# A change to a kernel

A Trainium2 kernel in Tile for eight cores. Each change is traced through the code before it is run; then its result is given, and at the end why.

## The inputs

From the reference program:

~~~python
D_MODEL = 1024
BATCH = 1
SEQ = 512
DEPTH = 2
CHUNK = 64
D_MIX = D_MODEL
N_Q_HEADS = 8
N_KV_HEADS = 2
HEAD_DIM = 64
D_ATTN = N_Q_HEADS * HEAD_DIM
D_KV = N_KV_HEADS * HEAD_DIM
WINDOW = 128
WINDOW_CHUNKS = WINDOW // CHUNK
D_CONV = D_MIX // 4
CONV_WIDTH = 31
D_SC = D_MIX // 4
SC_WIDTH = 3
N_IN = D_ATTN + 2 * D_KV + 2 * D_CONV + 3 * D_SC
D_FF = 2816
RMS_EPS = 1e-6
LN_EPS = 1e-5
NEG_INF = -1e30
kernel_name = "hybrid_conformer_shortconv_swa_sink_encoder"
_drawn_inputs = setup_float32
def setup_float32(seed: int = 0) -> dict:
    key = jax.random.key(0)
    ks = jax.random.split(key, 16)
    nrm = jax.random.normal
    f32 = jnp.float32
    x = nrm(ks[0], (BATCH, SEQ, D_MODEL), f32)
    g_norm = 1.0 + 0.02 * nrm(ks[1], (DEPTH, 3, D_MODEL), f32)
    w_ff_gate = nrm(ks[2], (DEPTH, 2, D_MODEL, D_FF), f32) * D_MODEL ** -0.5
    w_ff_up = nrm(ks[3], (DEPTH, 2, D_MODEL, D_FF), f32) * D_MODEL ** -0.5
    w_ff_down = nrm(ks[4], (DEPTH, 2, D_FF, D_MODEL), f32) * D_FF ** -0.5
    w_in = nrm(ks[5], (DEPTH, D_MODEL, N_IN), f32) * D_MODEL ** -0.5
    w_dw31 = nrm(ks[6], (DEPTH, CONV_WIDTH, D_CONV), f32) * CONV_WIDTH ** -0.5
    b_dw31 = 0.02 * nrm(ks[7], (DEPTH, D_CONV), f32)
    g_ln_conv = 1.0 + 0.02 * nrm(ks[8], (DEPTH, D_CONV), f32)
    b_ln_conv = 0.02 * nrm(ks[9], (DEPTH, D_CONV), f32)
    w_sc3 = nrm(ks[10], (DEPTH, SC_WIDTH, D_SC), f32) * SC_WIDTH ** -0.5
    sinks = 0.5 * nrm(ks[11], (DEPTH, N_Q_HEADS), f32)
    g_grp = 1.0 + 0.02 * nrm(ks[12], (DEPTH, D_MIX), f32)
    w_out = nrm(ks[13], (DEPTH, D_MIX, D_MODEL), f32) * D_MIX ** -0.5
    g_final = 1.0 + 0.02 * nrm(ks[14], (D_MODEL,), f32)
    return {"x": x, "g_norm": g_norm, "w_ff_gate": w_ff_gate, "w_ff_up": w_ff_up,
            "w_ff_down": w_ff_down, "w_in": w_in, "w_dw31": w_dw31, "b_dw31": b_dw31,
            "g_ln_conv": g_ln_conv, "b_ln_conv": b_ln_conv, "w_sc3": w_sc3, "sinks": sinks,
            "g_grp": g_grp, "w_out": w_out, "g_final": g_final}
def setup_float32(seed=0):
    import zlib
    import numpy as np
    out = dict(_drawn_inputs(seed))
    spreads = {}
    factors = {'g_ln_conv': 4.74, 'b_ln_conv': 4.794, 'sinks': 8.0, 'g_grp': 2.827, 'g_final': 2.886}
    for name, (base, spread) in spreads.items():
        noise = np.random.default_rng([zlib.crc32(name.encode()), seed]).standard_normal(out[name].shape)
        drawn = base * np.exp(spread * noise) if base else spread * noise
        out[name] = __import__('jax').numpy.asarray(drawn.astype(out[name].dtype))
    for name, factor in factors.items():
        out[name] = (out[name] * factor).astype(out[name].dtype)
    return out
def setup_inputs():
    return {k: jnp.asarray(v).astype(jnp.bfloat16) for k, v in setup_float32(0).items()}
~~~

## The kernel

This version passes the check below. Lines that stand in the diff are not repeated here, as marked.

~~~python
# ... lines 1 to 4 stand in the diff
AL = mybir.AluOpType
AF = mybir.ActivationFunctionType
BF = mybir.dt.bfloat16
# ... lines 8 to 13 stand in the diff
def input_shard_spec():
    return {
        "w_ff_gate": (None, None, None, SH),
# ... lines 17 to 40 stand in the diff
        for n in (1024, 512, 256):
            ones[n] = cst.tile([128, 128], BF, name=f"ones{n}")
            pool.memset(ones[n][:], 1.0 / n)
        one1 = cst.tile([128, 128], BF, name="one1")
        pool.memset(one1[:], 1.0)
        maskt = cst.tile([128, 128], BF, name="maskt")
# ... lines 47 to 116 stand in the diff
            y = tmp.tile([P, n], F32, name="rs_y" + tag)
            a = tmp.tile([P, n], F32, name="rs_a" + tag)
            z = tmp.tile([P, n], F32, name="rs_z" + tag)
            dve.tensor_scalar(s[:], src, float(eps), None, op0=AL.add)
            dve.tensor_scalar(y[:].bitcast(U32), s[:].bitcast(U32), 1, 0x7FFFFFFF,
                              op0=AL.logical_shift_right, op1=AL.bitwise_xor)
            dve.scalar_tensor_tensor(a[:], y[:], RS_C * RS_C, y[:], op0=AL.mult, op1=AL.mult)
            dve.tensor_tensor(a[:], a[:], s[:], op=AL.mult)
            dve.scalar_tensor_tensor(z[:], a[:], 3.0, y[:], op0=AL.subtract, op1=AL.mult)
            dve.scalar_tensor_tensor(a[:], z[:], RS_C * RS_C * 0.25, z[:], op0=AL.mult, op1=AL.mult)
# ... lines 127 to 166 stand in the diff
                    for j in range(2):
                        pe.transpose(pt[:, k, 128 * j:128 * j + 128], xn[j][:, 128 * (4 * q + k):128 * (4 * q + k) + 128], ident[:])
                for k in range(4):
                    kk = 4 * q + k
                    o = hf[h][:, :, kk, :]
                    i = pt[:, k, :].rearrange("p (b t) -> p b t", t=32)
                    if k % 2:
# ... lines 174 to 234 stand in the diff
            hw = act_p.tile([128, 8, 128], BF, name="hw")
            hc = act_p.tile([128, 8, 64], BF, name="hc")
# ... lines 237 to 271 stand in the diff
                dve.tensor_reduce(mx[:, g:g + 1], pS[g][:], axis=AX.X, op=AL.max)
            ngm = tmp.tile([128, 2], F32, name="m_ngm")
            dve.scalar_tensor_tensor(ngm[:], mx[:], -0.125, nsk[:, l, :], op0=AL.mult, op1=AL.min)
            E = tmp.tile([128, 2, 128], BF, name="m_E")
            sme = tmp.tile([128, 2], F32, name="m_sum")
            eme = tmp.tile([128, 2], F32, name="m_es")
            for g in range(2):
                act.activation(E[:, g, :], pS[g][:], AF.Exp, bias=ngm[:, g:g + 1], scale=0.125, accum_out=sme[:, g:g + 1])
                act.activation(eme[:, g:g + 1], sk[:, l, g:g + 1], AF.Exp, bias=ngm[:, g:g + 1])
            den = tmp.tile([128, 2], F32, name="m_den")
            dve.tensor_tensor(den[:], sme[:], eme[:], op=AL.add)
            dve.reciprocal(den[:], den[:])
# ... lines 284 to 335 stand in the diff
            t2 = tmp.tile([128, 2, 32], F32, name="m_t2")
            act.activation(t2[:], zn[:], AF.Tanh)
            dve.scalar_tensor_tensor(y[:, 4:6, :], t2[:], 1.0, zn[:], op0=AL.add, op1=AL.mult)
            yq = tmp.tile([128, 8, 32], BF, name="m_yq")
# ... lines 340 to 389 stand in the diff
~~~

## The check

Each version is built for the chip and then run in the instruction-level simulator with its race detector on. The run must end, and the outputs must be finite and agree with the reference within bounds. A version can fail by a data race, a semaphore race, a deadlock, NaN or inf, wrong values, a read of memory that it has not written, or a refusal by the build. The simulator fills memory that was never written with NaN and refuses most reads of bytes that still belong to an earlier tile. Tile gives a tile its slot at its first write; tiles of one tag take their slots in the order in which the code first writes them, while other ready work may be reordered; a deadlock over slots is found when the kernel is built.

## Change 1, to the kernel above

~~~diff
--- before.py
+++ after.py
@@ -1,4 +1,5 @@
 import numpy as np
+from contextlib import ExitStack
 from concourse import mybir, bass
 from concourse.masks import make_identity
 G = [list(range(8))]
@@ -8,6 +9,7 @@
 F32 = mybir.dt.float32
 U32 = mybir.dt.uint32
 AX = mybir.AxisListType
+ET = mybir.EngineType
 SH = ("core_a", "core_b", "hbm")
 FJ = [128, 128, 96]
 RS_C = 1.8348540878271592e-20
@@ -17,24 +19,103 @@
         "w_ff_up": (None, None, None, SH),
         "w_ff_down": (None, None, SH, None),
     }
+class Plan:
+    def __init__(self):
+        self.pe = 0.0
+        self.dma = 0.0
+        self.pool = 4.0
+        self.have = {}
+        self.marks = {}
+        self.loads = []
+        self.pool_q = []
+    def mark(self, k):
+        self.marks[k] = self.marks.get(k, 0) + 1
+    def pump(self):
+        while self.loads and self.dma <= self.pe + 1.0 and self.loads[0][0]():
+            _, cost, key, emit = self.loads.pop(0)
+            emit()
+            self.dma = max(self.dma, self.pe) + cost
+            if key:
+                self.have[key] = self.dma + 2.0
+        while self.pool_q and self.pool <= self.pe and self.pool_q[0][0]():
+            _, cost, emit = self.pool_q.pop(0)
+            emit()
+            self.pool = max(self.pool, self.pe) + cost
+    def exchange(self, start):
+        self.dma = max(self.dma, start) + 1.46
+        return self.dma + 0.5
+    def run(self, streams):
+        ready = [0.0] * len(streams)
+        live = set(range(len(streams)))
+        while live:
+            self.pump()
+            now = [s for s in sorted(live) if ready[s] <= self.pe]
+            if now:
+                s = now[0]
+            else:
+                s = min(live, key=lambda i: (ready[i], i))
+                self.pe = ready[s]
+                self.pump()
+            try:
+                cost, until = next(streams[s])
+            except StopIteration:
+                live.discard(s)
+                continue
+            self.pe += cost
+            ready[s] = max(until, self.pe)
 def kernel(tc, ins, outs):
     nc = tc.nc
     out = outs[0]
     pid = nc.partition_id()
     pe, dve, act, pool = nc.tensor, nc.vector, nc.scalar, nc.gpsimd
+    plan = Plan()
+    last = {}
     table = np.zeros((8, 128), np.float32)
     table[0:2, 0:64] = -1e30
     mask_tab = nc.inline_tensor(table, name="masktab")
-    from contextlib import ExitStack
     with ExitStack() as es:
         cst = es.enter_context(tc.sbuf_pool(name="cst", bufs=1))
-        ffw = es.enter_context(tc.sbuf_pool(name="ffw", bufs=2))
-        mxw = es.enter_context(tc.sbuf_pool(name="mxw", bufs=1))
         act_p = es.enter_context(tc.sbuf_pool(name="actp", bufs=2))
         tmp = es.enter_context(tc.sbuf_pool(name="tmp", bufs=2))
-        pg = es.enter_context(tc.psum_pool(name="pg", bufs=2))
-        pd = es.enter_context(tc.psum_pool(name="pd", bufs=2))
+        pf = es.enter_context(tc.psum_pool(name="pf", bufs=4))
         sm = es.enter_context(tc.psum_pool(name="sm", bufs=4))
+        wgs, wus, wds = ([cst.tile(sh, BF, name=f"{n}{i}") for i in range(2)]
+                         for n, sh in (("wg", [128, 8, 352]), ("wu", [128, 8, 352]), ("wd", [128, 3, 1024])))
+        stg = cst.tile([128, 4096], BF, name="stg")
+        xs = [stg[:, 1024 * i:1024 * i + 1024] for i in range(4)]
+        wqs = stg[:].rearrange("p (k c) -> p k c", c=512)
+        wq = cst.tile([128, 8, 512], BF, name="wq")
+        wr = cst.tile([128, 8, 1536], BF, name="wr")
+        wo = cst.tile([128, 8, 1024], BF, name="wo")
+        D = cst.tile([128, 68, 128], BF, name="D")
+        hb = [cst.tile([128, 10, 8, 32], BF, name=f"hb{h}") for h in range(2)]
+        hf = [cst.tile([128, 8, 8, 32], BF, name=f"hf{h}") for h in range(2)]
+        rv = [cst.tile([128, 8, 256], BF, name=f"rv{h}") for h in range(2)]
+        frt = cst.tile([64, 8, 1024], BF, name="frt")
+        fr = [frt[0:32], frt[32:64]]
+        xr = [cst.tile([128, 8, 32], F32, name=f"xr{h}") for h in range(2)]
+        for i in range(4):
+            nc.sync.dma_start(out=xs[i], in_=ins["x"][0, 128 * i:128 * i + 128, :])
+        xo = tmp.tile([64, 1024], BF, name="xo", bufs=1)
+        va = cst.tile([96, 128], BF, name="va")
+        vb = cst.tile([124, 128], BF, name="vb")
+        dq = nc.scalar.dma_start
+        dq(out=va[0:48, :], in_=ins["g_norm"].rearrange("l i (k p) -> (l i k) p", p=128))
+        for h in range(2):
+            dq(out=xo[32 * h:32 * h + 32, :], in_=ins["x"][0, bass.ds(256 * h + 32 * pid, 32), :])
+        dq(out=vb[:], in_=ins["w_dw31"].rearrange("l t (k p) -> (l t k) p", p=128))
+        dq(out=va[48:56, :], in_=ins["g_final"].rearrange("(k p) -> k p", p=128))
+        for l in range(2):
+            dq(out=va[56 + 8 * l:60 + 8 * l, :].rearrange("t (g d) -> t g d", g=2),
+               in_=ins["g_grp"][l, 0:512].rearrange("(g t d) -> t g d", g=2, d=64))
+            dq(out=va[60 + 8 * l:64 + 8 * l, :], in_=ins["g_grp"][l, 512:1024].rearrange("(k p) -> k p", p=128))
+        dq(out=va[72:76, :], in_=ins["b_dw31"].rearrange("l (k p) -> (l k) p", p=128))
+        dq(out=va[76:80, :], in_=ins["g_ln_conv"].rearrange("l (k p) -> (l k) p", p=128))
+        dq(out=va[80:84, :], in_=ins["b_ln_conv"].rearrange("l (k p) -> (l k) p", p=128))
+        dq(out=va[84:96, :], in_=ins["w_sc3"].rearrange("l t (k p) -> (l t k) p", p=128))
+        skb = cst.tile([128, 2, 2], BF, name="skb")
+        for t in range(4):
+            dq(out=skb[32 * t:32 * t + 32], in_=ins["sinks"].rearrange("l (g t) -> t l g", t=4)[t:t + 1].broadcast_to([32, 2, 2]))
         ident = cst.tile([128, 128], BF, name="ident")
         make_identity(nc, ident[:])
         ones = {}
@@ -47,70 +128,16 @@
         pool.memset(maskt[:], 0.0)
         for p0 in (0, 64):
             pool.dma_start(out=maskt[p0:p0 + 1, :], in_=mask_tab[bass.ds(pid, 1), :])
-        xst = mxw.tile([128, 4, 1024], BF, name="stg")
-        xs = [xst[:, i] for i in range(4)]
-        for i in range(4):
-            nc.sync.dma_start(out=xs[i], in_=ins["x"][0, 128 * i:128 * i + 128, :])
-        xo = tmp.tile([64, 1024], BF, name="xo", bufs=1)
-        def load_ff(l, i):
-            wg = ffw.tile([128, 8, 352], BF, name="wg")
-            wu = ffw.tile([128, 8, 352], BF, name="wu")
-            wd = ffw.tile([128, 3, 1024], BF, name="wd")
-            nc.sync.dma_start(out=wg[:], in_=ins["w_ff_gate"][l, i].rearrange("(k p) c -> p k c", p=128))
-            nc.sync.dma_start(out=wu[:], in_=ins["w_ff_up"][l, i].rearrange("(k p) c -> p k c", p=128))
-            nc.sync.dma_start(out=wd[:, 0:2], in_=ins["w_ff_down"][l, i, 0:256].rearrange("(k p) c -> p k c", p=128))
-            nc.sync.dma_start(out=wd[0:96, 2], in_=ins["w_ff_down"][l, i, 256:352])
-            return wg, wu, wd
-        def load_mix(l):
-            wqs = mxw.tile([128, 8, 512], BF, name="stg")
-            wq = mxw.tile([128, 8, 512], BF, name="wq")
-            wr = mxw.tile([128, 8, 1536], BF, name="wr")
-            wo = mxw.tile([128, 8, 1024], BF, name="wo")
-            nc.sync.dma_start(out=wqs[:], in_=ins["w_in"][l, :, 0:512].rearrange("(k p) c -> p k c", p=128))
-            for c in range(3):
-                nc.sync.dma_start(out=wr[:, :, 512 * c:512 * c + 512],
-                                  in_=ins["w_in"][l, :, 512 + 512 * c:1024 + 512 * c].rearrange("(k p) c -> p k c", p=128))
-            for g in range(2):
-                nc.sync.dma_start(out=wo[64 * g:64 * g + 64, 0:4, :],
-                                  in_=ins["w_out"][l, 256 * g:256 * g + 256, :].rearrange("(t d) c -> d t c", d=64))
-            nc.sync.dma_start(out=wo[:, 4:8, :], in_=ins["w_out"][l, 512:1024, :].rearrange("(k p) c -> p k c", p=128))
-            for k in range(8):
-                dve.tensor_copy(wq[:, k, :].rearrange("p (t g d) -> p g t d", g=2, d=64),
-                                wqs[:, k, :].rearrange("p (g t d) -> p g t d", g=2, d=64))
-            return wq, wr, wo
-        W = load_ff(0, 0)
-        va = cst.tile([96, 128], BF, name="va")
-        vb = cst.tile([124, 128], BF, name="vb")
-        dq = nc.scalar.dma_start
-        dq(out=va[0:48, :], in_=ins["g_norm"].rearrange("l i (k p) -> (l i k) p", p=128))
-        for h in range(2):
-            dq(out=xo[32 * h:32 * h + 32, :], in_=ins["x"][0, bass.ds(256 * h + 32 * pid, 32), :])
-        dq(out=va[48:56, :], in_=ins["g_final"].rearrange("(k p) -> k p", p=128))
-        for l in range(2):
-            dq(out=va[56 + 8 * l:60 + 8 * l, :].rearrange("t (g d) -> t g d", g=2),
-               in_=ins["g_grp"][l, 0:512].rearrange("(g t d) -> t g d", g=2, d=64))
-            dq(out=va[60 + 8 * l:64 + 8 * l, :], in_=ins["g_grp"][l, 512:1024].rearrange("(k p) -> k p", p=128))
-        dq(out=va[72:76, :], in_=ins["b_dw31"].rearrange("l (k p) -> (l k) p", p=128))
-        dq(out=va[76:80, :], in_=ins["g_ln_conv"].rearrange("l (k p) -> (l k) p", p=128))
-        dq(out=va[80:84, :], in_=ins["b_ln_conv"].rearrange("l (k p) -> (l k) p", p=128))
-        dq(out=va[84:96, :], in_=ins["w_sc3"].rearrange("l t (k p) -> (l t k) p", p=128))
-        dq(out=vb[:], in_=ins["w_dw31"].rearrange("l t (k p) -> (l t k) p", p=128))
-        skb = cst.tile([128, 2, 2], BF, name="skb")
-        for t in range(4):
-            dq(out=skb[32 * t:32 * t + 32], in_=ins["sinks"].rearrange("l (g t) -> t l g", t=4)[t:t + 1].broadcast_to([32, 2, 2]))
+        pool.memset(hb[0][:, 0:2], 0.0)
         cv = cst.tile([128, 224], F32, name="cv")
-        pst = sm.tile([128, 2, 128], BF, name="ps")
-        pe.transpose(pst[:, 0, 0:96], va[:], ident[0:96, 0:96])
-        pe.transpose(pst[:, 1, 0:124], vb[:], ident[0:124, 0:124])
-        dve.tensor_copy(cv[:, 0:96], pst[:, 0, 0:96])
-        dve.tensor_scalar(cv[:, 96:220], pst[:, 1, 0:124], 0.5, None, op0=AL.mult)
-        dve.tensor_scalar(cv[:, 76:84], cv[:, 76:84], 0.5, None, op0=AL.mult)
         nsk = cst.tile([128, 2, 2], F32, name="nsk")
-        dve.tensor_scalar(nsk[:], skb[:], -1.0, None, op0=AL.mult)
         sk = cst.tile([128, 2, 2], F32, name="sk")
-        dve.tensor_copy(sk[:], skb[:])
+        def mm(*a, **k):
+            last["pe"] = pe.matmul(*a, **k)
         def gcol(r, n=8):
             return cv[:, r:r + n]
+        def bc(ap, n):
+            return ap.unsqueeze(2).broadcast_to([ap.shape[0], ap.shape[1], n])
         def rsqrt4(src, eps, n, tag):
             P = src.shape[0]
             s = tmp.tile([P, n], F32, name="rs_s" + tag)
@@ -127,40 +154,110 @@
             dve.tensor_tensor(a[:], a[:], s[:], op=AL.mult)
             dve.scalar_tensor_tensor(y[:], a[:], 3.0, z[:], op0=AL.subtract, op1=AL.mult)
             return y, 0.25 * RS_C
-        def bc(ap, n):
-            return ap.unsqueeze(2).broadcast_to([ap.shape[0], ap.shape[1], n])
-        def norm_send(xr, grow, dst):
-            sq = tmp.tile([128, 8, 32], BF, name="n_sq")
-            act.activation(sq[:], xr[:], AF.Square)
-            xg = tmp.tile([128, 8, 32], F32, name="n_xg")
-            dve.tensor_tensor(xg[:], xr[:], bc(gcol(grow), 32), op=AL.mult)
-            ps = sm.tile([128, 32], F32, name="ps")
+        def mid(ap, n):
+            return ap.unsqueeze(1).broadcast_to([ap.shape[0], n, ap.shape[1]])
+        SYNC = mybir.DependencyInfo(mybir.DependencyClass.Sync, mybir.DependencyReason.DATA)
+        def load(dst, src):
+            def emit():
+                i = nc.sync.dma_start(out=dst, in_=src)
+                if "pe" in last:
+                    tc.add_manual_dep(i.ins, last["pe"].ins.name, SYNC, reason="pace")
+            return emit
+        def add_load(gate, cost, key, dst, src):
+            plan.loads.append((gate, cost, key, load(dst, src)))
+        def yes():
+            return True
+        def count(k, n=2):
+            return lambda: plan.marks.get(k, 0) >= n
+        def add_ff(l, i, gate):
+            s = (2 * l + i) % 2
+            for k in (0, 4):
+                for w, n in ((wgs, "w_ff_gate"), (wus, "w_ff_up")):
+                    add_load(gate, 1.15, f"gu{l}{i}", w[s][:, k:k + 4],
+                             ins[n][l, i, 128 * k:128 * k + 512].rearrange("(k p) c -> p k c", p=128))
+            for j in range(3):
+                add_load(gate, 0.75, f"dn{l}{i}", wds[s][0:FJ[j], j], ins["w_ff_down"][l, i, 128 * j:128 * j + FJ[j]])
+        def add_win(l, gate):
+            for k in (0, 4):
+                add_load(gate, 1.6, f"q{l}", wqs[:, k:k + 4],
+                         ins["w_in"][l, 128 * k:128 * k + 512, 0:512].rearrange("(k p) c -> p k c", p=128))
+            for c in range(6):
+                add_load(gate, 1.6, f"r{l}", wr[:, :, 256 * c:256 * c + 256],
+                         ins["w_in"][l, :, 512 + 256 * c:768 + 256 * c].rearrange("(k p) c -> p k c", p=128))
+        def add_wout(l, gate):
+            for g in range(2):
+                add_load(gate, 1.6, f"o{l}", wo[64 * g:64 * g + 64, 0:4, :],
+                         ins["w_out"][l, 256 * g:256 * g + 256, :].rearrange("(t d) c -> d t c", d=64))
+            for k in (4, 6):
+                add_load(gate, 1.6, f"o{l}", wo[:, k:k + 2, :],
+                         ins["w_out"][l, 128 * k:128 * k + 256, :].rearrange("(k p) c -> p k c", p=128))
+        def arrived(key):
+            return lambda: key in plan.have and plan.have[key] + 0.5 <= plan.pe
+        def both(a, b):
+            return lambda: a() and b()
+        def add_perm(l, gate):
+            def one(k):
+                def emit():
+                    pool.tensor_copy(wq[:, k, :].rearrange("p (t g d) -> p g t d", g=2, d=64),
+                                     wqs[:, k, :].rearrange("p (g t d) -> p g t d", g=2, d=64))
+                    if k == 7:
+                        plan.have[f"p{l}"] = plan.pool + 1.0
+                return emit
             for k in range(8):
-                pe.matmul(ps[:], ones[1024][:], sq[:, k, :], start=(k == 0), stop=(k == 7))
-            r, f = rsqrt4(ps[:], 1e-6, 32, "n")
-            dve.scalar_tensor_tensor(dst, xg[:], f, r[:].unsqueeze(1).broadcast_to([128, 8, 32]),
-                                     op0=AL.mult, op1=AL.mult)
-        hb = [cst.tile([128, 10, 8, 32], BF, name=f"hb{h}") for h in range(2)]
-        hf = [cst.tile([128, 8, 8, 32], BF, name=f"hf{h}") for h in range(2)]
-        rv = [cst.tile([128, 8, 256], BF, name=f"rv{h}") for h in range(2)]
-        frt = cst.tile([64, 8, 1024], BF, name="frt")
-        fr = [frt[0:32], frt[32:64]]
-        pool.memset(hb[0][:, 0:2], 0.0)
-        xr = [cst.tile([128, 8, 32], F32, name=f"xr{h}") for h in range(2)]
-        pso = sm.tile([128, 8, 64], BF, name="ps")
-        for k in range(8):
-            pe.transpose(pso[:, k, :], xo[:, 128 * k:128 * k + 128], ident[0:64, 0:64])
-        for h in range(2):
-            dve.tensor_copy(xr[h][:], pso[:, :, 32 * h:32 * h + 32])
-        for h in range(2):
+                plan.pool_q.append((gate, 1.07, one(k)))
+        def add_diag(l, gate):
+            def one(i):
+                w = cv[:, 96 + 62 * l + i:97 + 62 * l + i] if i < 62 else cv[:, 22 + 6 * l + i:23 + 6 * l + i]
+                def emit():
+                    pool.tensor_scalar(D[:, i, :], ident[:], w, None, op0=AL.mult)
+                    if i == 67:
+                        plan.have[f"D{l}"] = plan.pool + 0.5
+                return emit
+            for i in range(68):
+                plan.pool_q.append((gate, 0.3, one(i)))
+        add_ff(0, 0, yes)
+        add_win(0, count("pro"))
+        add_wout(0, count("pro"))
+        add_ff(0, 1, count("pro"))
+        add_ff(1, 0, count("ff00"))
+        add_win(1, count("proj0"))
+        add_wout(1, count("mix0"))
+        add_ff(1, 1, count("ff01"))
+        add_diag(0, yes)
+        add_perm(0, arrived("q0"))
+        add_diag(1, count("mix0"))
+        add_perm(1, arrived("q1"))
+        def need(*keys):
+            while any(k not in plan.have for k in keys):
+                yield 0.0, plan.pe + 0.5
+            yield 0.0, max(plan.have[k] for k in keys)
+        def vectors():
+            pst = sm.tile([128, 2, 128], BF, name="ps")
+            pe.transpose(pst[:, 0, 0:96], va[:], ident[0:96, 0:96])
+            pe.transpose(pst[:, 1, 0:124], vb[:], ident[0:124, 0:124])
+            dve.tensor_copy(cv[:, 0:96], pst[:, 0, 0:96])
+            dve.tensor_scalar(cv[:, 96:220], pst[:, 1, 0:124], 0.5, None, op0=AL.mult)
+            dve.tensor_scalar(cv[:, 76:84], cv[:, 76:84], 0.5, None, op0=AL.mult)
+            dve.tensor_scalar(nsk[:], skb[:], -1.0, None, op0=AL.mult)
+            dve.tensor_copy(sk[:], skb[:])
+        def own_x():
+            pso = sm.tile([128, 8, 64], BF, name="ps")
+            for k in range(8):
+                pe.transpose(pso[:, k, :], xo[:, 128 * k:128 * k + 128], ident[0:64, 0:64])
+            for h in range(2):
+                dve.tensor_copy(xr[h][:], pso[:, :, 32 * h:32 * h + 32])
+        def prologue(h):
             ss = tmp.tile([128, 2], F32, name="p_ss")
             xn = [xs[2 * h], xs[2 * h + 1]]
             junk = tmp.tile([128, 1024], BF, name="p_junk", bufs=1)
             for j in range(2):
-                act.activation(junk[:], xs[2 * h + j], AF.Square, scale=1.0 / 32, accum_out=ss[:, j:j + 1])
+                act.activation(junk[:], xn[j], AF.Square, scale=1.0 / 32, accum_out=ss[:, j:j + 1])
             r, f = rsqrt4(ss[:], 1e-6, 2, "p")
             for j in range(2):
-                dve.tensor_scalar(xn[j], xs[2 * h + j], r[:, j:j + 1], f, op0=AL.mult, op1=AL.mult)
+                dve.tensor_scalar(xn[j], xn[j], r[:, j:j + 1], f, op0=AL.mult, op1=AL.mult)
+            yield 0.0, 6.0 + h
+            if h == 0:
+                vectors()
             for q in range(2):
                 pt = sm.tile([128, 4, 256], BF, name="ps")
                 for k in range(4):
@@ -174,61 +271,75 @@
                         dve.tensor_scalar(o, i, cv[:, kk:kk + 1], None, op0=AL.mult)
                     else:
                         act.activation(o, i, AF.Copy, scale=cv[:, kk:kk + 1])
-        def ff(h, hT, W, cc, sem):
-            wg, wu, wd = W
+            if h == 1:
+                own_x()
+            plan.mark("pro")
+            yield 1.2, plan.pe + 1.2 + 1.0
+        def ff(l, i, h, cc, sem):
+            s = (2 * l + i) % 2
+            wg, wu, wd = wgs[s], wus[s], wds[s]
+            hT = hf[h]
+            yield from need(f"gu{l}{i}")
             aT = act_p.tile([128, 3, 256], BF, name="aT")
             for j in range(3):
                 M = FJ[j]
-                ps = pg.tile([128, 2, 256], F32, name="pgu")
+                ps = pf.tile([128, 2, 256], F32, name="pf")
                 for e, w in enumerate((wg, wu)):
                     for k in range(8):
-                        pe.matmul(ps[0:M, e, :].rearrange("p (b t) -> p b t", t=32), w[:, k, 128 * j:128 * j + M],
-                                  hT[:, :, k, :], start=(k == 0), stop=(k == 7))
+                        mm(ps[0:M, e, :].rearrange("p (b t) -> p b t", t=32), w[:, k, 128 * j:128 * j + M],
+                           hT[:, :, k, :], start=(k == 0), stop=(k == 7))
+                    if e == 0:
+                        yield 1.05, 0
                 th = tmp.tile([128, 256], F32, name="f_th")
                 t1 = tmp.tile([128, 256], F32, name="f_t1")
                 act.activation(th[0:M], ps[0:M, 0, :], AF.Tanh, scale=0.5)
                 dve.scalar_tensor_tensor(t1[0:M], th[0:M], 1.0, ps[0:M, 1, :], op0=AL.add, op1=AL.mult)
                 dve.tensor_tensor(aT[0:M, j, :], t1[0:M], ps[0:M, 0, :], op=AL.mult)
+                yield 1.05, (plan.pe + 1.05 + 1.5 if j == 2 else 0)
+            yield from need(f"dn{l}{i}")
             snd = act_p.tile([128, 8, 256], BF, name="snd")
             sv = snd[:].rearrange("p s (d t) -> p d s t", t=32)
             for d2 in range(4):
-                ps = pd.tile([128, 2, 256], F32, name="pdn")
+                ps = pf.tile([128, 2, 256], F32, name="pf")
                 for e in range(2):
                     dt = 2 * d2 + e
                     for j in range(3):
-                        pe.matmul(ps[:, e, :], wd[0:FJ[j], j, 128 * dt:128 * dt + 128], aT[0:FJ[j], j, :],
-                                  start=(j == 0), stop=(j == 2))
+                        mm(ps[:, e, :], wd[0:FJ[j], j, 128 * dt:128 * dt + 128], aT[0:FJ[j], j, :],
+                           start=(j == 0), stop=(j == 2))
                 for e in range(2):
                     act.activation(sv[:, 2 * d2 + e], ps[:, e, :].rearrange("p (s t) -> p s t", t=32), AF.Copy)
+                if d2 < 3:
+                    yield 0.8, 0
+            plan.mark(f"ff{l}{i}")
             n = cc.remote_dma_broadcast_einops(rv[h][:], snd[:], remote_sem=sem, rearrange="R P S F -> S P R F")
             cc.wait_inc(sem, n, acquire=[rv[h][:]])
-        def reduce_x(h):
+            yield 0.8, plan.exchange(plan.pe + 0.8 + 1.2)
             ps = sm.tile([128, 256], F32, name="ps")
             for r in range(8):
-                pe.matmul(ps[:], ident[:], rv[h][:, r, :], start=(r == 0), stop=(r == 7))
+                mm(ps[:], ident[:], rv[h][:, r, :], start=(r == 0), stop=(r == 7))
             dve.scalar_tensor_tensor(xr[h][:], ps[:].rearrange("p (d t) -> p d t", t=32), 0.25, xr[h][:],
                                      op0=AL.mult, op1=AL.add)
-        def gather(cc, sem, dst, dtile, src):
+            yield 1.0, 0
+        def norm(h, grow, dst):
+            sq = tmp.tile([128, 8, 32], BF, name="n_sq")
+            act.activation(sq[:], xr[h][:], AF.Square)
+            xg = tmp.tile([128, 8, 32], F32, name="n_xg")
+            dve.tensor_tensor(xg[:], xr[h][:], bc(gcol(grow), 32), op=AL.mult)
+            yield 0.0, plan.pe + 1.0
+            ps = sm.tile([128, 32], F32, name="ps")
+            for k in range(8):
+                mm(ps[:], ones[1024][:], sq[:, k, :], start=(k == 0), stop=(k == 7))
+            r, f = rsqrt4(ps[:], 1e-6, 32, "n")
+            dve.scalar_tensor_tensor(dst, xg[:], f, mid(r[:], 8), op0=AL.mult, op1=AL.mult)
+        def gather(cc, sem, dst, src):
             n = cc.remote_dma_broadcast_einops(dst, src, remote_sem=sem, repeat="R p f -> S p R f")
-            cc.wait_inc(sem, n, acquire=[dtile])
-        def norm_gather(h, grow, cc, sem, dst, dtile):
+            cc.wait_inc(sem, n, acquire=[dst])
+        def norm_gather(h, grow, cc, sem, dst):
             hs = act_p.tile([128, 256], BF, name="hs")
-            norm_send(xr[h], grow, hs[:].rearrange("p (d t) -> p d t", t=32))
-            gather(cc, sem, dst, dtile, hs[:])
-        def build_diag(l):
-            D = mxw.tile([128, 68, 128], BF, name="D")
-            for i in range(68):
-                if i < 62:
-                    w = cv[:, 96 + 62 * l + i:97 + 62 * l + i]
-                else:
-                    w = cv[:, 84 + 6 * l + i - 62:85 + 6 * l + i - 62]
-                if i % 3:
-                    act.activation(D[:, i, :], ident[:], AF.Copy, scale=w)
-                else:
-                    dve.tensor_scalar(D[:, i, :], ident[:], w, None, op0=AL.mult)
-            return D
-        def mix(l, h, MW, D):
-            wq, wr, wo = MW
+            yield from norm(h, grow, hs[:].rearrange("p (d t) -> p d t", t=32))
+            gather(cc, sem, dst, hs[:])
+            yield 0.25, plan.exchange(plan.pe + 0.25 + 2.8)
+        def mix(l, h):
             b = hb[h]
             if h == 1:
                 dve.tensor_copy(b[:, 0:2], hb[0][:, 8:10])
@@ -237,35 +348,36 @@
             key0 = nc.s_assert_within(pid & 6, 0, 6)
             dve.tensor_copy(hw[:].rearrange("p k (b t) -> p b k t", t=32), b[:, bass.ds(key0, 4)])
             act.activation(hc[:].rearrange("p k (b t) -> p b k t", t=32), b[:, bass.ds(1 + pid, 2)], AF.Copy)
+            yield 0.0, plan.pe + 0.9
+            yield from need(f"p{l}", f"r{l}")
             p1 = sm.tile([128, 256], F32, name="ps")
             for t in range(4):
                 for k in range(8):
-                    pe.matmul(p1[:, 32 * t:32 * t + 32], wq[:, k, 128 * t:128 * t + 128], hc[:, k, 32:64],
-                              start=(k == 0), stop=(k == 7))
+                    mm(p1[:, 32 * t:32 * t + 32], wq[:, k, 128 * t:128 * t + 128], hc[:, k, 32:64],
+                       start=(k == 0), stop=(k == 7))
             for k in range(8):
-                pe.matmul(p1[:, 128:256], wr[:, k, 0:128], hw[:, k, :], start=(k == 0), stop=(k == 7))
+                mm(p1[:, 128:256], wr[:, k, 0:128], hw[:, k, :], start=(k == 0), stop=(k == 7))
             qk = tmp.tile([128, 256], BF, name="m_qk")
             act.activation(qk[:], p1[:], AF.Copy)
-            p2 = sm.tile([128, 192], F32, name="ps")
-            for k in range(8):
-                pe.matmul(p2[:, 0:128], hw[:, k, :], wr[:, k, 128:256], start=(k == 0), stop=(k == 7))
-            for c in range(2):
+            yield 1.4, 0
+            pa = sm.tile([128, 4, 64], F32, name="ps")
+            for i, c0 in enumerate([256, 384, 512, 640]):
                 for k in range(8):
-                    pe.matmul(p2[:, 128 + 32 * c:160 + 32 * c], wr[:, k, 768 + 128 * c:896 + 128 * c], hc[:, k, 32:64],
-                              start=(k == 0), stop=(k == 7))
-            vs = tmp.tile([128, 128], BF, name="m_v")
-            dve.tensor_copy(vs[:], p2[:, 0:128])
-            sbs = tmp.tile([128, 2, 32], F32, name="m_sb")
-            dve.tensor_copy(sbs[:], p2[:, 128:192].rearrange("p (c t) -> p c t", t=32))
+                    mm(pa[:, i, :], wr[:, k, c0:c0 + 128], hc[:, k, :], start=(k == 0), stop=(k == 7))
+            th = tmp.tile([128, 2, 64], F32, name="m_th")
+            act.activation(th[:], pa[:, 2:4, :], AF.Tanh, scale=0.5)
+            zp = tmp.tile([128, 4, 64], BF, name="m_zp")
+            dve.scalar_tensor_tensor(zp[:, 0:2, :], th[:], 1.0, pa[:, 0:2, :], op0=AL.add, op1=AL.mult)
+            yield 1.1, 0
             pS = []
             for g in range(2):
                 p = sm.tile([128, 128], F32, name="ps")
                 lo = 64 * g
                 if h == 0:
-                    pe.matmul(p[:], one1[lo:lo + 64, :], maskt[lo:lo + 64, :], start=True, stop=False)
+                    mm(p[:], one1[lo:lo + 64, :], maskt[lo:lo + 64, :], start=True, stop=False)
                 for t in range(4):
-                    pe.matmul(p[32 * t:32 * t + 32, :], qk[lo:lo + 64, 32 * t:32 * t + 32], qk[lo:lo + 64, 128:256],
-                              start=(h == 1), stop=True, tile_position=(lo, 32 * t))
+                    mm(p[32 * t:32 * t + 32, :], qk[lo:lo + 64, 32 * t:32 * t + 32], qk[lo:lo + 64, 128:256],
+                       start=(h == 1), stop=True, tile_position=(lo, 32 * t))
                 pS.append(p)
             mx = tmp.tile([128, 2], F32, name="m_mx")
             for g in range(2):
@@ -284,52 +396,72 @@
             Pn = tmp.tile([128, 2, 128], BF, name="m_P")
             for g in range(2):
                 dve.tensor_scalar(Pn[:, g, :], E[:, g, :], den[:, g:g + 1], None, op0=AL.mult)
+            tP = plan.pe + 0.5 + 2.6
+            yield 0.5, 0
+            pc = sm.tile([128, 320], F32, name="ps")
+            pcv = pc[:, 0:256].rearrange("p (i t) -> p i t", t=64)
+            for i, c0 in enumerate([1024, 1152, 1280, 1408]):
+                for k in range(8):
+                    mm(pcv[:, i, :], wr[:, k, c0:c0 + 128], hc[:, k, :], start=(k == 0), stop=(k == 7))
+            for c in range(2):
+                for k in range(8):
+                    mm(pc[:, 256 + 32 * c:288 + 32 * c], wr[:, k, 768 + 128 * c:896 + 128 * c], hc[:, k, 32:64],
+                       start=(k == 0), stop=(k == 7))
+            scs = tmp.tile([128, 2, 64], F32, name="m_sc")
+            act.activation(scs[:], pcv[:, 0:2, :], AF.Copy)
+            dve.tensor_tensor(zp[:, 2:4, :], scs[:], pcv[:, 2:4, :], op=AL.mult)
+            sbs = tmp.tile([128, 2, 32], F32, name="m_sb")
+            act.activation(sbs[:], pc[:, 256:320].rearrange("p (c t) -> p c t", t=32), AF.Copy)
+            yield 1.5, 0
+            p2 = sm.tile([128, 128], F32, name="ps")
+            for k in range(8):
+                mm(p2[:], hw[:, k, :], wr[:, k, 128:256], start=(k == 0), stop=(k == 7))
+            vs = tmp.tile([128, 128], BF, name="m_v")
+            act.activation(vs[:], p2[:], AF.Copy)
+            plan.mark(f"proj{l}")
+            yield 0.55, 0
+            yield from need(f"D{l}")
+            pz = sm.tile([128, 4, 32], F32, name="ps")
+            y = tmp.tile([128, 8, 32], F32, name="m_y")
+            for c in range(2):
+                for t in range(31):
+                    mm(pz[:, c, :], D[:, 2 * t + c, :], zp[:, c, 2 + t:34 + t], start=(t == 0), stop=(t == 30))
+            for c in range(2):
+                for t in range(3):
+                    mm(pz[:, 2 + c, :], D[:, 62 + 2 * t + c, :], zp[:, 2 + c, 30 + t:62 + t], start=(t == 0), stop=(t == 2))
+            zb = tmp.tile([128, 2, 32], BF, name="m_zb")
+            dve.tensor_tensor(zb[:], pz[:, 0:2, :], bc(gcol(72 + 2 * l, 2), 32), op=AL.add)
+            dve.tensor_tensor(y[:, 6:8, :], pz[:, 2:4, :], sbs[:], op=AL.mult)
+            tz = plan.pe + 1.9 + 0.4
+            yield 1.9, tP
             pT = sm.tile([128, 2, 128], BF, name="ps")
             for g in range(2):
                 pe.transpose(pT[:, g, :], Pn[:, g, :], ident[:])
             PT = tmp.tile([128, 2, 128], BF, name="m_PT")
-            dve.tensor_copy(PT[:], pT[:])
-            pO = sm.tile([128, 128], F32, name="ps")
-            for g in range(2):
-                pe.matmul(pO[64 * g:64 * g + 64, :], vs[:, 64 * g:64 * g + 64], PT[:, g, :], start=True, stop=True,
-                          tile_position=(0, 64 * g))
-            y = tmp.tile([128, 8, 32], F32, name="m_y")
-            act.activation(y[:, 0:4, :], pO[:].rearrange("p (t q) -> p t q", q=32), AF.Copy)
-            pc = sm.tile([128, 8, 64], F32, name="ps")
-            cols = [256, 384, 512, 640, 1024, 1152, 1280, 1408]
-            for i, c0 in enumerate(cols):
-                for k in range(8):
-                    pe.matmul(pc[:, i, :], wr[:, k, c0:c0 + 128], hc[:, k, :], start=(k == 0), stop=(k == 7))
-            th = tmp.tile([128, 2, 64], F32, name="m_th")
-            act.activation(th[:], pc[:, 2:4, :], AF.Tanh, scale=0.5)
-            zp = tmp.tile([128, 4, 64], BF, name="m_zp")
-            dve.scalar_tensor_tensor(zp[:, 0:2, :], th[:], 1.0, pc[:, 0:2, :], op0=AL.add, op1=AL.mult)
-            scs = tmp.tile([128, 2, 64], F32, name="m_sc")
-            act.activation(scs[:], pc[:, 4:6, :], AF.Copy)
-            dve.tensor_tensor(zp[:, 2:4, :], scs[:], pc[:, 6:8, :], op=AL.mult)
-            pz = sm.tile([128, 4, 32], F32, name="ps")
-            for c in range(2):
-                for t in range(31):
-                    pe.matmul(pz[:, c, :], D[:, 2 * t + c, :], zp[:, c, 2 + t:34 + t], start=(t == 0), stop=(t == 30))
-            for c in range(2):
-                for t in range(3):
-                    pe.matmul(pz[:, 2 + c, :], D[:, 62 + 2 * t + c, :], zp[:, 2 + c, 30 + t:62 + t], start=(t == 0), stop=(t == 2))
-            dve.tensor_tensor(y[:, 6:8, :], pz[:, 2:4, :], sbs[:], op=AL.mult)
-            zb = tmp.tile([128, 2, 32], BF, name="m_zb")
-            dve.tensor_tensor(zb[:], pz[:, 0:2, :], bc(gcol(72 + 2 * l, 2), 32), op=AL.add)
+            act.activation(PT[:], pT[:], AF.Copy)
+            tO = plan.pe + 0.15 + 0.6
+            yield 0.15, tz
             pm = sm.tile([128, 32], F32, name="ps")
             for c in range(2):
-                pe.matmul(pm[:], ones[256][:], zb[:, c, :], start=(c == 0), stop=(c == 1))
+                mm(pm[:], ones[256][:], zb[:, c, :], start=(c == 0), stop=(c == 1))
             zc = tmp.tile([128, 2, 32], F32, name="m_zc")
-            dve.tensor_tensor(zc[:], zb[:], pm[:].unsqueeze(1).broadcast_to([128, 2, 32]), op=AL.subtract)
+            dve.tensor_tensor(zc[:], zb[:], mid(pm[:], 2), op=AL.subtract)
             zq = tmp.tile([128, 2, 32], BF, name="m_zq")
             act.activation(zq[:], zc[:], AF.Square)
+            tq = plan.pe + 0.06 + 0.8
+            yield 0.06, tO
+            pO = sm.tile([128, 128], F32, name="ps")
+            for g in range(2):
+                mm(pO[64 * g:64 * g + 64, :], vs[:, 64 * g:64 * g + 64], PT[:, g, :], start=True, stop=True,
+                   tile_position=(0, 64 * g))
+            act.activation(y[:, 0:4, :], pO[:].rearrange("p (t q) -> p t q", q=32), AF.Copy)
+            yield 0.15, tq
             pv = sm.tile([128, 32], F32, name="ps")
             for c in range(2):
-                pe.matmul(pv[:], ones[256][:], zq[:, c, :], start=(c == 0), stop=(c == 1))
+                mm(pv[:], ones[256][:], zq[:, c, :], start=(c == 0), stop=(c == 1))
             r, f = rsqrt4(pv[:], 1e-5, 32, "n")
             zn = tmp.tile([128, 2, 32], F32, name="m_zn")
-            dve.scalar_tensor_tensor(zn[:], zc[:], f, r[:].unsqueeze(1).broadcast_to([128, 2, 32]), op0=AL.mult, op1=AL.mult)
+            dve.scalar_tensor_tensor(zn[:], zc[:], f, mid(r[:], 2), op0=AL.mult, op1=AL.mult)
             for c in range(2):
                 dve.tensor_scalar(zn[:, c, :], zn[:, c, :], cv[:, 76 + 2 * l + c:77 + 2 * l + c],
                                   cv[:, 80 + 2 * l + c:81 + 2 * l + c], op0=AL.mult, op1=AL.add)
@@ -340,50 +472,61 @@
             act.activation(yq[:], y[:], AF.Square)
             yg = tmp.tile([128, 8, 32], F32, name="m_yg")
             dve.tensor_tensor(yg[:], y[:], bc(gcol(56 + 8 * l), 32), op=AL.mult)
+            yield 0.06, plan.pe + 3.8
             pr = sm.tile([128, 3, 32], F32, name="ps")
             grp = [(0, 4, 512), (4, 2, 256), (6, 2, 256)]
             for gi, (s0, n, cnt) in enumerate(grp):
                 for i in range(n):
-                    pe.matmul(pr[:, gi, :], ones[cnt][:], yq[:, s0 + i, :], start=(i == 0), stop=(i == n - 1))
+                    mm(pr[:, gi, :], ones[cnt][:], yq[:, s0 + i, :], start=(i == 0), stop=(i == n - 1))
             r, f = rsqrt4(pr[:].rearrange("p g t -> p (g t)"), 1e-6, 96, "g")
             yb = tmp.tile([128, 8, 32], BF, name="m_yb")
             for gi, (s0, n, cnt) in enumerate(grp):
                 dve.scalar_tensor_tensor(yb[:, s0:s0 + n, :], yg[:, s0:s0 + n, :], f,
-                                         r[:, 32 * gi:32 * gi + 32].unsqueeze(1).broadcast_to([128, n, 32]),
-                                         op0=AL.mult, op1=AL.mult)
+                                         mid(r[:, 32 * gi:32 * gi + 32], n), op0=AL.mult, op1=AL.mult)
+            yield 0.25, plan.pe + 2.9
+            yield from need(f"o{l}")
             pw = sm.tile([128, 8, 32], F32, name="ps")
             for dt in range(8):
                 for k in range(8):
-                    pe.matmul(pw[:, dt, :], wo[:, k, 128 * dt:128 * dt + 128], yb[:, k, :], start=(k == 0), stop=(k == 7))
+                    mm(pw[:, dt, :], wo[:, k, 128 * dt:128 * dt + 128], yb[:, k, :], start=(k == 0), stop=(k == 7))
             dve.tensor_tensor(xr[h][:], xr[h][:], pw[:], op=AL.add)
+            plan.mark(f"mix{l}")
+            yield 1.75, 0
+        def final(h, cc, sem):
+            hs = act_p.tile([128, 256], BF, name="hs")
+            yield from norm(h, 48, hs[:].rearrange("p (d t) -> p d t", t=32))
+            yield 0.25, plan.pe + 0.25 + 2.3
+            pt = sm.tile([32, 1024], BF, name="ps")
+            for k in range(8):
+                pe.transpose(pt[:, 128 * k:128 * k + 128], hs[:, 32 * k:32 * k + 32], ident[:])
+            fst = act_p.tile([64, 1024], BF, name="fs")
+            fs = fst[32 * h:32 * h + 32]
+            dve.tensor_copy(fs[:, 0:512], pt[:, 0:512])
+            act.activation(fs[:, 512:1024], pt[:, 512:1024], AF.Copy)
+            gather(cc, sem, fr[h], fs)
+            nc.sync.dma_start(out=out[0, 256 * h:256 * h + 256, :].rearrange("(r t) c -> t r c", t=32), in_=fr[h])
+            yield 0.6, 0
         with tc.collective(replica_groups=G, shared_outs=[t[:] for t in (*hb, *hf, *rv)] + fr, sems=24) as cc:
-            sems = iter(cc.sems)
-            for l in range(2):
-                MW = load_mix(l)
-                D = build_diag(l)
-                for h in range(2):
-                    ff(h, hf[h], W, cc, next(sems))
-                    reduce_x(h)
-                    norm_gather(h, 24 * l + 8, cc, next(sems), hb[h][:, 2:10].rearrange("p b k t -> p b (k t)"), hb[h][:, 2:10])
-                W = load_ff(l, 1)
-                for h in range(2):
-                    mix(l, h, MW, D)
-                    norm_gather(h, 24 * l + 16, cc, next(sems), hf[h][:].rearrange("p b k t -> p b (k t)"), hf[h][:])
-                W2 = load_ff(1, 0) if l == 0 else None
-                for h in range(2):
-                    ff(h, hf[h], W, cc, next(sems))
-                    reduce_x(h)
+            sems = list(cc.sems)
+            def stream(h):
+                it = iter(sems[12 * h:12 * h + 12])
+                hfv = hf[h][:].rearrange("p b k t -> p b (k t)")
+                hbv = hb[h][:, 2:10].rearrange("p b k t -> p b (k t)")
+                yield from prologue(h)
+                for l in range(2):
+                    yield from ff(l, 0, h, cc, next(it))
+                    yield from norm_gather(h, 24 * l + 8, cc, next(it), hbv)
+                    plan.mark(f"h{l}{h}")
+                    if h == 1:
+                        while f"h{l}0" not in plan.marks:
+                            yield 0.0, plan.pe + 0.5
+                    yield from mix(l, h)
+                    yield from norm_gather(h, 24 * l + 16, cc, next(it), hfv)
+                    yield from ff(l, 1, h, cc, next(it))
                     if l == 0:
-                        norm_gather(h, 24, cc, next(sems), hf[h][:].rearrange("p b k t -> p b (k t)"), hf[h][:])
+                        yield from norm_gather(h, 24, cc, next(it), hfv)
                     else:
-                        hs = act_p.tile([128, 256], BF, name="hs")
-                        norm_send(xr[h], 48, hs[:].rearrange("p (d t) -> p d t", t=32))
-                        pf = sm.tile([32, 1024], BF, name="ps")
-                        for k in range(8):
-                            pe.transpose(pf[:, 128 * k:128 * k + 128], hs[:, 32 * k:32 * k + 32], ident[:])
-                        fst = act_p.tile([64, 1024], BF, name="fs")
-                        fs = fst[32 * h:32 * h + 32]
-                        dve.tensor_copy(fs, pf[:])
-                        gather(cc, next(sems), fr[h], frt[32 * h:32 * h + 32], fs)
-                        nc.sync.dma_start(out=out[0, 256 * h:256 * h + 256, :].rearrange("(r t) c -> t r c", t=32), in_=fr[h])
-                W = W2
+                        yield from final(h, cc, next(it))
+            with tc.manual_schedule(engines={ET.PE, ET.Activation, ET.DVE, ET.Pool, ET.SP}):
+                plan.run([stream(0), stream(1)])
+            assert not plan.loads and not plan.pool_q, (len(plan.loads), len(plan.pool_q))
~~~

### Trace

1. Hunks in order.
 - Imports and `ET`.
 - `Plan`: a build-time clock that decides the order in which generator steps, weight loads and Pool work are emitted.
 - Pools: `ffw`, `mxw`, `pg`, `pd` go; `pf` (4 PSUM buffers) arrives. Weights, `stg`, `wq`, `wr`, `wo`, `D`, `hb`, `hf`, `rv`, `xr` become fixed `cst` tiles.
 - The `cv`, `nsk`, `sk` writes move from straight-line code into `vectors()`.
 - `load` adds a Sync edge from the last matmul to each weight DMA. `add_perm` and `add_diag` put the `wq` permutation and the diagonals of `D` on Pool.
 - `prologue`, `ff`, `norm`, `mix`, `final` become generators; `mix` reorders its projections.
 - `acquire` now names `dst`. Each stream takes its own 12 semaphores.
 - A manual schedule covers PE, Activation, DVE, Pool and SP, and inside it `plan.run` traces the two streams, the weight loads and the queued Pool work.

2. PSUM slots. Could a `ps` tile stay live over a yield while others fill `sm`? In `mix`, `p1`, `pa`, the two `pS`, `pc`, `p2`, `pz`, `pT`, `pm`, `pO`, `pv`, `pr` and `pw` are each written and last read between two yields. Banks: `pf` 4 plus `sm` 4 is 8, and the largest tile `[128, 2, 256]` F32 is 2048 bytes, one bank. In `ff`, one `pf` tile per stream spans `yield 1.05, 0`, so at most 2 of 4 are held. The slot suspicion closes there.

3. SBUF slots with `bufs=2`. Tiles living over yields are `aT`, `snd`, `hw`, `hc`, `m_zp`, `m_P`, `m_y`, `n_sq`, `n_xg`: one per stream and two streams. Each stream's earlier instance is finished before its next is written, so no cycle forms.

4. Weight overwrites. `add_ff(1, 0, count("ff00"))` reuses set 0; `plan.mark(f"ff{l}{i}")` follows the last down matmul and the count is 2, so all readers are traced. `add_win(1, count("proj0"))` follows `p2`, the last `wr` reader. `wqs` shares `stg` with `xs`; `count("pro")` waits for both prologues. `wo` and `D` of layer 1 wait for `mix0`, both streams. These writes come after the reads in trace order.

5. Remote buffers. Ten semaphores per stream are drawn (ff, two gathers, ff, gather, for each layer, with the final gather last), within 12. A new `hf[h]` gather from a peer needs this core's `rv` contribution, which depends on the matmuls that read the old `hf[h]`. `acquire=[dst]` still names the gathered bytes. For `hb[1][:, 0:2]`, stream 1 loops until `h{l}0` is marked, so the copy is traced after the stream 0 gather.

6. New Pool operands. `pool.tensor_scalar(D[:, i, :], ident[:], w, None, op0=AL.mult)` touches only SBUF, and the Trainium skill's PSUM page forbids Pool only PSUM operands. Column indices: `i=0`, `l=0` gives `cv[:, 96:97]`; `i=62` gives `cv[:, 84:85]`; `i=67` gives column 89. Layer 1 ends its taps at 96+62+61=219. All match the packing `va` 0..95 and `vb` 96..219. The remaining question is who writes `cv` before the first of these reads.

7. The writer of `cv`. The removed straight-line lines wrote it before any diagonal was built. Now the only writers are in `vectors()`:
 `dve.tensor_copy(cv[:, 0:96], pst[:, 0, 0:96])` and `dve.tensor_scalar(cv[:, 96:220], ...)`.
 It is called in `prologue(0)` after `yield 0.0, 6.0 + h`. The reader is queued by `add_diag(0, yes)`, whose gate is always true; only `self.pool <= self.pe` holds it, with `self.pool = 4.0` at the start.

8. `plan.run` by hand.
 - Trip 1: `pe=0`, `pool=4.0`; `pump` emits loads, while the Pool test 4.0 <= 0 is false. `now=[0,1]`, so stream 0 runs to its first yield, giving `ready[0]=6.0`, `pe=0`.
 - Trip 2: `pump` again holds Pool. `now=[1]`; stream 1 runs, `ready[1]=7.0`, `pe=0`.
 - Trip 3: `pump` holds Pool. `now` is empty, so `s=0`, `self.pe = ready[s]` sets 6.0, and then `self.pump()` runs before `next(streams[s])`. The test is 4.0 <= 6.0 with the gate true. The head of `pool_q` is `one(0)`, so `pool.tensor_scalar(D[:, 0, :], ident[:], cv[:, 96:97], ...)` is emitted. Then `pool = max(4.0, 6.0) + 0.3 = 6.3`, and the loop stops after one.
 - Only now does `next(streams[0])` enter `vectors()` and emit the writes of `cv`.

9. Could something close this? The dependency tracker works on the order in which code is traced: the read of `cv[:, 96:97]` has no earlier writer, and the later DVE write becomes a write after read that waits for it. No earlier line writes `cv`; `cst.tile([128, 224], F32, name="cv")` is followed by no memset. The manual schedule fixes only the order within each engine, Pool and DVE included, so the order between the two is not repaired. Column 96 is tap 0, channel block 0 of layer 0, and nothing rewrites `D[:, 0, :]` before `pz` of layer 0. The other 67 diagonals come at `pool` 6.3 and later, after `vectors()`.

10. A middle and the last trip. For diagonal 1 the next `pump` with `pe >= 6.3` comes once stream 0 has returned from `vectors()`, so its read is ordered after the write. Diagonal 67 sets `have["D0"]`, so `need("D0")` ends. The fault is confined to one instruction, but it is certain because the planner has no chip-dependent input.

11. Weighing. Slot use, weight reuse and remote ordering showed no fault. The read of `cv` column 96 before its first write happens in every build. Tile gives a tile its slot at first write, so this read also comes before `cv` has one; a build stop over that ordering, or the NaN filling reaching the convolution, are alternative faces of the same fault. The forecast is a read of memory that was never written.

Verdict before the run: it reads memory that it has not written, or goes out of bounds (chance of passing: 4 in 100).

### Result

The version read memory that it had not written, or went out of bounds.

~~~text
concourse.bass_interp.WorkerFailure: Worker process crashed during simulation: 1 (exit code 1), 2 (exit code 1), 3 (exit code 1), 4 (exit code 1), 5 (exit code 1), 6 (exit code 1), 7 (exit code 1), 8 (exit code 1)
Worker 1 raised RuntimeError: Attempt to read data for sbuf tensor cv_179 (id: 36) accessed memory that's uninitialized
(The other workers' errors are in this exception's `raised`, and on stderr.)
~~~

## Trying a fix

Steps 7 and 8 found this fault: the uninitialized read of `cv_179` is the Pool diagonal `one(0)`, reading `cv[:, 96:97]` before `vectors()`. The repair must make the gate of `add_diag(0, yes)` follow those writes; a mark does so at any planner clock, unlike a later `self.pool`.

~~~diff
--- before.py
+++ after.py
@@ -224,5 +224,5 @@
         add_wout(1, count("mix0"))
         add_ff(1, 1, count("ff01"))
-        add_diag(0, yes)
+        add_diag(0, count("vec", 1))
         add_perm(0, arrived("q0"))
         add_diag(1, count("mix0"))
@@ -259,4 +259,5 @@
             if h == 0:
                 vectors()
+                plan.mark("vec")
             for q in range(2):
                 pt = sm.tile([128, 4, 256], BF, name="ps")
~~~

No diagonal can now be traced before both writes of `cv`. The first comes at the pump with `pe` 7.2. `need` keeps advancing the clock until `D0` and `p0` exist, so the queue still empties before the assert. Slot and weight tests do not depend on this gate. The remaining risk is a second fault in the manual order or the remote exchanges that the early stop hid, so passing is likely but not certain. Chance of passing: 83 in 100.

The patched version passed the check.

The run confirms that holding the diagonals behind the writes of `cv` was enough, and no second fault showed; it was not run on a chip. The patch cures the fault and keeps the planner and the Pool diagonals, giving up only the earliest emission. Calling `vectors()` before `plan.run` would also put the writes first in trace order (not run). The forecast's "both writes of `cv`" miscounts: three DVE instructions write it, the last scaling `cv[:, 76:84]`.

## Why change 1 failed

The rule, that a `tensor_scalar` read of a tile needs an earlier traced writer, comes from the code's emission order and the check's statement. Dependencies follow trace order, so nothing makes Pool wait for a DVE write traced later. On a chip the first diagonal would be the identity scaled by whatever bytes `cv` held before, and it would enter `pz`, so the result would be harmed (not run). In the passing kernel straight-line code wrote `cv` before `build_diag`.

The trace in hindsight. Step 8 decided it: trip 3 of `plan.run` holds; recounted, 4.0 <= 6.0 lets one diagonal through and 6.3 <= 6.0 then fails.

Step 2 stands: no `ps` tile in its list spans a yield.

Step 5 holds in its count: each layer draws `ff`, gather, gather, `ff`, and then a gather or `final`. That is five, so ten is right and so is the order listed.

Step 1 is false in two details. `hb`, `hf`, `rv` and `xr` do not become `cst` tiles, since the removed lines already took them from `cst`. The Sync edge is not on each weight DMA, since `if "pe" in last` leaves it off the loads emitted before the first `mm`.

Step 3 is false in its list, which leaves out other tiles that live over a yield: `m_qk`, `m_v`, `m_sb`, `m_PT`, `m_zb`, `m_zc`, `m_zq`, `m_yq`, `m_yg`, `m_yb` and, in `final`, `hs`. They too are one per stream, so its conclusion is not changed. Neither slip bears on the failure, and the patched version passed with these lines unchanged.

Step 7 is false where it gives two writers as the only ones: `dve.tensor_scalar(cv[:, 76:84], cv[:, 76:84], 0.5, ...)` in `vectors()` is a third. It does not touch column 96. Step 8 says that trip 1 emits loads; it emits one, since the first puts `dma` at 1.15 and 1.15 <= 1.0 is false. The Pool count does not depend on it.

The failing run settles step 11's open doubt: the build did not stop, and the simulator did, at the read.

To carry over. When straight-line setup moves into a generator driven by a build-time clock, check for every queue able to emit a reader that the writer is traced first. A gate on a mark set after the writer ensures this; a clock value does so only where the planner's arithmetic puts the emission after the writer.
